# A change to a kernel

A Trainium2 kernel in raw Bass. Each change is traced through the code before it is run; then its result is given, and at the end why.

## The inputs

From the reference program:

~~~python
D_MODEL = 1024
BATCH = 1
SEQ = 512
DEPTH = 1
HG_HEADS = 4
HG_KDIM = 128
HG_VDIM = 128
HG_WIDTH = HG_HEADS * HG_VDIM
HG_FDIM = HG_HEADS * HG_KDIM
HG_CHUNK = 64
ATT_HEADS = 4
ATT_HEAD_DIM = 128
ATT_WIDTH = ATT_HEADS * ATT_HEAD_DIM
IDX_HEADS = 8
IDX_DIM = 64
INDEX_TOPK_MAX = 256
QUERY_BLOCK = 128
D_MIX = HG_WIDTH + ATT_WIDTH
ROPE_THETA = 500000.0
ROPE_FRACTION = 4
D_FF = -(-8 * D_MODEL // (3 * 256)) * 256
N_MOD = 6
EPS = 1e-6
IN_SIZES = (HG_FDIM, HG_FDIM, HG_WIDTH, HG_WIDTH,
            ATT_WIDTH, ATT_WIDTH, ATT_WIDTH,
            IDX_HEADS * IDX_DIM, IDX_DIM, IDX_HEADS)
D_IN = sum(IN_SIZES)
kernel_name = "hymba_hgrn2_dsa_block"
_drawn_inputs = setup_inputs
def setup_inputs(seed: int = 0) -> dict:
    key = jax.random.key(seed)
    ks = jax.random.split(key, 20)
    nrm = lambda k, shape, s: jax.random.normal(k, shape, jnp.float32) * s
    gain = lambda k, shape: 1.0 + 0.02 * jax.random.normal(k, shape, jnp.float32)
    x = nrm(ks[0], (BATCH, SEQ, D_MODEL), 1.0)
    c = nrm(ks[1], (BATCH, D_MODEL), 1.0)
    positions = (jnp.arange(SEQ, dtype=jnp.int32)[None, :]
                 + jax.random.randint(ks[2], (BATCH, 1), 0, 4096, dtype=jnp.int32))
    return {
        "x": x,
        "c": c,
        "positions": positions,
        "w_ada": nrm(ks[3], (DEPTH, D_MODEL, N_MOD * D_MODEL), 0.5 * D_MODEL ** -0.5),
        "b_ada": nrm(ks[4], (DEPTH, N_MOD * D_MODEL), 0.01),
        "norm_pre_mix": gain(ks[5], (DEPTH, D_MODEL)),
        "norm_post_mix": gain(ks[6], (DEPTH, D_MODEL)),
        "norm_pre_ffn": gain(ks[7], (DEPTH, D_MODEL)),
        "norm_post_ffn": gain(ks[8], (DEPTH, D_MODEL)),
        "w_in": nrm(ks[9], (DEPTH, D_MODEL, D_IN), D_MODEL ** -0.5),
        "hgrn_lower_bound": nrm(ks[10], (DEPTH + 1, HG_FDIM), 1.0),
        "hgrn_out_norm": gain(ks[11], (DEPTH, HG_WIDTH)),
        "idx_k_norm_w": gain(ks[12], (DEPTH, IDX_DIM)),
        "idx_k_norm_b": nrm(ks[13], (DEPTH, IDX_DIM), 0.02),
        "w_out": nrm(ks[14], (DEPTH, D_MIX, D_MODEL), D_MIX ** -0.5),
        "w_ffn_in": nrm(ks[15], (DEPTH, D_MODEL, 2 * D_FF), D_MODEL ** -0.5),
        "w_ffn_out": nrm(ks[16], (DEPTH, D_FF, D_MODEL), D_FF ** -0.5),
    }
def setup_inputs(seed=0):
    import zlib
    import numpy as np
    out = dict(_drawn_inputs(seed))
    spreads = {}
    factors = {'b_ada': 3.092,
     'norm_pre_mix': 4.832,
     'norm_post_mix': 8.0,
     'norm_pre_ffn': 22.583,
     'norm_post_ffn': 35.699,
     'hgrn_out_norm': 8.0,
     'idx_k_norm_w': 8.0,
     'idx_k_norm_b': 8.0}
    for name, (base, spread) in spreads.items():
        noise = np.random.default_rng([zlib.crc32(name.encode()), seed]).standard_normal(out[name].shape)
        drawn = base * np.exp(spread * noise) if base else spread * noise
        out[name] = __import__('jax').numpy.asarray(drawn.astype(out[name].dtype))
    for name, factor in factors.items():
        out[name] = (out[name] * factor).astype(out[name].dtype)
    return out
~~~

## The kernel

This version passes the check below. Parts that the changes do not touch are left out, as marked.

~~~python
from contextlib import ExitStack
import numpy as np
import concourse.bass as bass
from concourse import mybir
P = 128
D_MODEL = 1024
SEQ = 512
HG_HEADS = 4
ATT_HEADS = 4
HEAD = 128
IDX_HEADS = 8
IDX_DIM = 64
# ... lines 13 to 16 left out
KT = D_MODEL // P
TT = SEQ // P
# ... lines 19 to 21 left out
IK_COLS = IDX_DIM + IDX_HEADS
D_IN = COL_IK + IK_COLS
G_IDX, G_HG, G_ATT, G_OUT, G_FIN, G_FOUT = 0, 5, 21, 33, 41, 85
N_GROUPS = G_FOUT + FT
U_HG, U_ATT, U_OUT, U_FIN, U_FOUT = (1, 1, 1, 2), (5, 5, 5), (9, 9, 9, 6), (11, 11, 11, 8), (22, 22, 22, 19)
ADA_ON_VE, ADA_ON_POOL = (6, 8, 10, 12, 14, 15), (5, 7, 9, 11, 13)
# ... lines 28 to 34 left out
def build(nc, x, c, positions, w_ada, b_ada, norm_pre_mix, norm_post_mix, norm_pre_ffn, norm_post_ffn, w_in,
# ... lines 36 to 40 left out
    with ctx:
# ... lines 42 to 53 left out
        bias = sb("bias", 1280)
        rope = sb("rope", 2048)
        adaw = [sb(f"adaw{s}", 1024) for s in range(2)]
        ada_part = sb("ada_part", 4 * P)
        gate_ffn = sb("gate_ffn", D_MODEL)
        masks = sb("masks", 7 * P)
        ident = sb("ident", P)
        ones = sb("ones", P)
# ... lines 62 to 72 left out
        hg_par = sb("hg_par", 3 * HG_HEADS)
        hp, hp_out = sb("hp", 2), sb("hp_out", 1)
        lb_diff = sb("lb_diff", HG_HEADS)
# ... lines 76 to 79 left out
        mx, nmx, rs, ri = sb("mx", TT), sb("nmx", TT), sb("rs", TT), sb("ri", TT)
        def part(t, at, n=SEQ):
            return t[:, at:at + n]
        f_, q_sig, q_raw, g_sig, g_raw, q_f, k_b, tot, i_t, i_tok, o_sq, o_rstd, o_n = (
            part(act, n * SEQ) for n in range(13))
        att_hg = act[:, 13 * SEQ:13 * SEQ + 2560]
        at_diag = att_hg.rearrange("p (c x) -> p c x", x=SEQ + P)[:, :, 0:P]
        xn = part(act, 0, TT * D_MODEL)
        h32 = [part(act, n) for n in (4096, 4608, 9728, 10752)]
        junk = part(act, 5120, 1024)
        y_tmp = [part(act, 6144), part(act, 6656)]
        diag = part(act, 0, 2048)
        ang = [part(act, 7168 + SEQ * n) for n in range(4)]
        pos_i = part(act, 9216)
        pos, turn_fix = part(act, 5120), part(act, 5632)
        f_w, g_w = part(act, 9216), part(act, 9728)
        xr = part(res, 0, TT * D_MODEL)
        iq = part(res, 0, 2048)
        ik, ikw, r_tmp = part(res, 2048), part(res, 2560), part(res, 3072)
        relu = [part(res, 3584), part(res, 4096)]
        r_tmp2 = part(res, 4608)
        pt = part(res, 0, 2048)
        aq, ak, av, av_tok = part(res, 2048), part(res, 2560), part(res, 3072), part(res, 3584)
        p_off = [4096, 4224, 4480, 4864]
        probs = [part(res, p_off[t], P * (t + 1)) for t in range(TT)]
        gate_mix = part(score, 0, 1024)
        s_off = [None, 0, 256, 640]
        b_off = [0, 128, 384, 768]
# ... lines 108 to 113 stand in the diff
                                                       (res, 4096), (act, 6144), (gate_ffn, 0))])
        ps = [ctx.enter_context(nc.psum_tensor(f"ps{b}", [P, SEQ], f32)) for b in range(8)]
        const_step, consts = sem("const_step"), sem("consts")
        prm_loaded, pos_loaded = sem("prm_loaded"), sem("pos_loaded")
        x_loaded = [sem(f"x_loaded{t}") for t in range(TT)]
        start_loaded = [sem(f"start_loaded{n}") for n in range(START_ADA)]
# ... lines 120 to 123 left out
        ada_used, mod_ok, scale_ok = sem("ada_used"), sem("mod_ok"), sem("scale_ok")
        ada_step, ada_sum = sem("ada_step"), sem("ada_sum")
        ada_start, ada_first, ada_late = sem("ada_start"), sem("ada_first"), sem("ada_late")
        w_loaded = [sem(f"w_loaded{s}") for s in range(4)]
        hi_ok, lo_ok, group_done = sem("hi_ok"), sem("lo_ok"), sem("group_done")
# ... lines 129 to 145 left out
        a_raw, a_swap, a_t, a_rope, v_mm, v_ok = (sem(n) for n in ("a_raw", "a_swap", "a_t", "a_rope", "v_mm", "v_ok"))
        lg_mm, lg_ok, nm_ok, exp_ok, ri_ok, p_ok, pt_mm, pt_ok, pv_mm, att_out = (sem(n) for n in (
            "lg_mm", "lg_ok", "nm_ok", "exp_ok", "ri_ok", "p_ok", "pt_mm", "pt_ok", "pv_mm", "att_out"))
        raw_taken, tile_done, yb_ok = sem("raw_taken"), sem("tile_done"), sem("yb_ok")
        gc_ok, diag_ok, gate_mm, gate_ok = sem("gc_ok"), sem("diag_ok"), sem("gate_mm"), sem("gate_ok")
        xs_hi, xs_ok = sem("xs_hi"), sem("xs_ok")
# ... lines 152 to 159 left out
        def _(sp):
# ... lines 161 to 171 left out
            def load_cols(src, col, n, slot):
                sp.dma_start(w_raw[slot][:, 0:KT * n].rearrange("p (k n) -> p k n", k=KT),
                             src[0].rearrange("(k p) n -> p k n", p=P)[:, :, ds(col, n)]).then_inc(w_loaded[slot], 16)
            def load_rows(src, k, slot):
                sp.dma_start(w_raw[slot][:, :], src[0][ds(k * P, P), :]).then_inc(w_loaded[slot], 16)
            for n in range(4):
                load_cols(w_in, COL_IQ + n * P, P, idx_slot(n)[0])
            sp.wait_ge(lo_ok, 1)
            load_cols(w_in, COL_IK, IK_COLS, 3)
            hg_cols = (COL_F, COL_Q, COL_I, COL_G)
            def load_hg(h, j):
                wait_apart(lo_ok, h * 4 + (j + 2))
                load_cols(w_in, h * P + hg_cols[j], P, j)
            def load_att(h, j):
                wait_apart(lo_ok, h * 3 + (19 + j))
                load_cols(w_in, h * P + (COL_AQ, COL_AK, COL_AV)[j], P, j)
            def load_out(k, free):
                wait_apart(lo_ok, free)
                load_rows(w_out, k, k % 4)
            def load_ada(col, c):
                sp.dma_start(adaw[c % 2][:, :].rearrange("p (k n) -> p k n", k=KT),
                             ada_cols(col)).then_inc(ada_loaded[c % 2], 16)
            def load_gates_ada(s, c):
                if isinstance(s, int) and s == 0 and c < 2:
                    sp.wait_ge(ada_used, START_ADA)
                else:
                    wait_apart(ada_step, s * 16 + (4 * c - 4))
                load_ada(s * 2 + ((16, 17, 40, 41)[c]), c)
            def load_norm_ada(h, pair):
                if isinstance(h, int) and h == 1 and pair == 0:
                    sp.wait_ge(ada_step, 16 * HG_HEADS + 16)
                else:
                    wait_apart(ada_late, h * 32 + (16 * pair - 32))
                for c in range(2):
                    load_ada(h * 4 + (24 + 2 * pair + c), c)
            def load_first_norm_ada(c):
                sp.wait_ge(ada_step, 16 * HG_HEADS + 4 * c - 4)
# ... lines 209 to 215 left out
            with sp.Fori(0, 2) as s:
# ... lines 217 to 228 left out
            load_att(0, 0)
            load_gates_ada(3, 0)
            load_att(0, 1)
            load_gates_ada(3, 1)
            load_att(0, 2)
            load_gates_ada(3, 2)
            load_gates_ada(3, 3)
            load_att(1, 0)
            load_first_norm_ada(0)
            load_att(1, 1)
            load_first_norm_ada(1)
            load_att(1, 2)
            load_first_norm_ada(2)
            load_att(2, 0)
# ... lines 243 to 257 stand in the diff
            load_out(3, 33)
            load_out(4, 34)
            for k in range(5, KT):
                load_out(k, 30 + k)
            sp.wait_ge(att_out, ATT_HEADS)
            for t in range(TT):
                sp.dma_start(xr[:, t * D_MODEL:(t + 1) * D_MODEL], x[0, t * P:(t + 1) * P, :]).then_inc(x_again, 16)
            with sp.Fori(0, FT // 2) as i:
                for u, (tile, half) in enumerate(((0, 0), (0, 1), (1, 0), (1, 1))):
                    wait_apart(lo_ok, i * 4 + (G_FIN - 3 + u))
                    load_cols(w_ffn_in, i * 256 + (half * D_FF + tile * P), P, u)
            with sp.Fori(0, FT // 4) as i:
                for u in range(4):
                    wait_apart(lo_ok, i * 4 + (G_FOUT - 3 + u))
                    load_rows(w_ffn_out, i * 4 + u, u)
            for k in range(FT // 4 * 4, FT):
                sp.wait_ge(lo_ok, G_FOUT - 3 + k)
# ... lines 275 to 280 left out
        def _(pool):
# ... lines 282 to 286 left out
            step(pool.memset(ones[:, :], 1.0))
            step(pool.memset(eps[:, :], EPS))
            step(pool.affine_select(out=ident[:, :], in_=ones[:, :], compare_op=ALU.is_equal, fill=0.0, base=0,
                                    pattern=[[-1, P]], channel_multiplier=1))
            for half in range(2):
                step(pool.tensor_copy(dup[0:IDX_DIM, half * IDX_DIM:(half + 1) * IDX_DIM],
                                      ident[0:IDX_DIM, 0:IDX_DIM]))
            step(pool.memset(swap_head[:, :], 0.0))
            for lo in range(2):
                step(pool.affine_select(out=swap_head[:, 16 * lo:16 * lo + 16], in_=swap_head[:, 16 * lo:16 * lo + 16],
                                        compare_op=ALU.not_equal, fill=1.0, base=0 if lo else -16,
                                        pattern=[[-1, 16]], channel_multiplier=1))
            step(pool.memset(swap_idx[:, :], 0.0))
            for lo in range(2):
                v = swap_idx[:, :].rearrange("p (b n) -> p b n", b=2)[:, :, 8 * lo:8 * lo + 8]
                step(pool.affine_select(out=v, in_=v, compare_op=ALU.not_equal, fill=1.0, base=0 if lo else -8,
                                        pattern=[[-IDX_DIM, 2], [-1, 8]], channel_multiplier=1))
            step(pool.memset(bias_t[0], 0.0))
            step(pool.affine_select(out=bias_t[0], in_=bias_t[0], compare_op=ALU.is_ge, fill=NEG, base=0,
                                    pattern=[[-1, P]], channel_multiplier=1))
            for n in range(7):
# ... lines 308 to 312 left out
                step(pool.affine_select(out=m, in_=m, compare_op=ALU.is_ge, fill=0.0, base=0,
                                        pattern=[[-2 * h, nb], [0, 2 * h]], channel_multiplier=1))
                step(pool.affine_select(out=m, in_=m, compare_op=ALU.is_ge, fill=0.0, base=h - 1,
                                        pattern=[[2 * h, nb], [0, 2 * h]], channel_multiplier=-1))
            pool.memset(top8[:, :], 0.0).then_inc(consts, 1)
            def split_lo(g, slot, n=1024):
                pool.wait_ge(hi_ok, g + 1)
                pool.tensor_tensor(w_lo[slot][:, 0:n], w_raw[slot][:, 0:n], w_hi[slot][:, 0:n].bitcast(f32),
                                   ALU.subtract).then_inc(lo_ok, 1)
# ... lines 322 to 324 left out
            def ada_column(s, c):
                wait_apart(ada_loaded[c % 2], s * 32 + (c // 2 * 16 + 16))
                if c == 0 and not (isinstance(s, int) and s == 0):
                    wait_apart(ada_sum, s)
                ada_product(adaw[c % 2], ada_part[:, c * P:(c + 1) * P], ada_step, s * 16 + 4 * c)
# ... lines 330 to 341 left out
            for n in range(5):
                split_lo(n, idx_slot(n)[0], KT * IK_COLS if n == 4 else 1024)
            split_lo(G_HG, 0)
            split_lo(G_HG + 1, 1)
            def stage_hg(h):
                for j, slot in enumerate((2, 3, 0, 1)):
                    split_lo(h * 4 + (G_HG + 2 + j), slot)
                    ada_column(h, j)
            def stage_att(h):
                for j, slot in enumerate((2, 0, 1)):
                    split_lo(h * 3 + (G_ATT + 2 + j), slot)
            for j, slot in enumerate((2, 3, 0, 1)):
                split_lo(G_HG + 2 + j, slot)
            for c in range(4):
                ada_column(0, c)
            with pool.Fori(1, HG_HEADS) as h:
                stage_hg(h)
            for j, slot in enumerate((2, 0, 1)):
                split_lo(G_ATT + 2 + j, slot)
                ada_column(HG_HEADS, j)
            ada_column(HG_HEADS, 3)
            with pool.Fori(1, ATT_HEADS) as h:
                stage_att(h)
            def split_x_lo(k):
                pool.wait_ge(xs_hi, k + 1)
# ... lines 367 to 376 stand in the diff
                for u in range(4):
                    split_lo(i * 4 + (G_FIN + u), u)
            with pool.Fori(0, FT // 4) as i:
                for u in range(4):
                    split_lo(i * 4 + (G_FOUT + u), u)
            for k in range(FT // 4 * 4, FT):
                split_lo(G_FOUT + k, k % 4)
        @block.scalar
        def _(sc):
            def split_hi(slot, use, free, n=1024):
                sc.wait_ge(w_loaded[slot], use * 16 + 16)
                if free is not None:
                    sc.wait_ge(group_done, free)
# ... lines 390 to 392 left out
            for at, src, n in rows:
                sc.dma_start(prm_rows[at:at + n, :], src.rearrange("o (n p) -> (o n) p", p=P)).then_inc(prm_loaded, 16)
# ... lines 395 to 404 left out
            def row_stats(seen, t):
# ... lines 406 to 413 left out
                sc.activation(junk, xr[:, t * D_MODEL:(t + 1) * D_MODEL], ACT.Square,
                              accum_out=ss[:, t:t + 1]).then_inc(ss_ok, 1)
                sc.wait_ge(ss_ok, n + 1)
                sc.activation(rstd[:, t:t + 1], ss[:, t:t + 1], ACT.Ln, scale=1.0 / D_MODEL,
                              bias=eps[:, :]).then_inc(ln_ok, 1)
                sc.wait_ge(ln_ok, n + 1)
                sc.activation(rstd[:, t:t + 1], rstd[:, t:t + 1], ACT.Exp, scale=-0.5).then_inc(rstd_ok, 1)
            def norm_hi(seen, shift_at, scale_cols):
                for k in range(0, KT, 2):
# ... lines 423 to 426 left out
                    sc.activation(h32[(k + 1) % 4], ps[k + 1][:, :], ACT.Identity, scale=scale_cols[:, k + 1:k + 2],
                                  bias=mod[:, shift_at + k + 1:shift_at + k + 2]).then_inc(h32_odd, 1)
# ... lines 429 to 443 left out
            for n in range(5):
                rows = IK_COLS if n == 4 else P
                sc.wait_ge(group_done, n + 1)
# ... lines 447 to 460 left out
            sc.activation(relu[1][0:IDX_DIM, :], ps[6][0:IDX_DIM, :], ACT.Ln, scale=1.0 / IDX_DIM,
                          bias=eps[0:IDX_DIM, :]).then_inc(ikln, 1)
            sc.wait_ge(ikln, 1)
            sc.activation(relu[1][0:IDX_DIM, :], relu[1][0:IDX_DIM, :], ACT.Exp, scale=-0.5).then_inc(ikr_ok, 1)
            def hg_f(hh):
                sc.wait_ge(group_done, hh * 4 + (G_HG + 1))
# ... lines 467 to 470 left out
            def hg_q(hh):
                sc.wait_ge(group_done, hh * 4 + (G_HG + 2))
# ... lines 473 to 475 left out
            def hg_i(hh):
                sc.wait_ge(group_done, hh * 4 + (G_HG + 3))
                sc.activation(i_t, ps[1][:, :], ACT.Copy).then_inc(i_raw, 1)
                split_hi(0, hh + (U_HG[0] + 1), hh * 4 + 6)
            def hg_g(hh):
                sc.wait_ge(group_done, hh * 4 + (G_HG + 4))
# ... lines 482 to 491 left out
            def att_raw(h, js=(0, 1, 2)):
                for j, dst in ((j, (aq, ak, av)[j]) for j in js):
                    sc.wait_ge(group_done, h * 3 + (G_ATT + j + 1))
                    sc.activation(dst, ps[(1, 0, 1)[j]][:, :], ACT.Copy).then_inc(a_raw, 1)
                    if j == 0:
                        split_hi(2, h + U_ATT[2], h * 3 + 21)
                    else:
                        split_hi(j - 1, h + (U_ATT[j - 1] + 1), h * 3 + (G_ATT + j))
            def hg_body(h, last):
                sc.wait_ge(iv_mm, h + 1)
                sc.activation(i_tok, ps[6][:, :], ACT.Copy).then_inc(iv_ok, 1)
                if last:
                    att_raw(0, (0, 1))
# ... lines 505 to 511 left out
                if last:
                    att_raw(0, (2,))
# ... lines 514 to 517 left out
                sc.activation(o_rstd, ps[4][:, :], ACT.Ln, scale=1.0 / HEAD, bias=eps[:, :]).then_inc(oln_ok, 1)
                sc.wait_ge(oln_ok, h + 1)
                sc.activation(o_rstd, o_rstd, ACT.Exp, scale=-0.5).then_inc(ors_ok, 1)
            sc.wait_ge(wt_mm, 1)
            sc.activation(w_tok[:, :], ps[7][:, 0:IDX_HEADS * TT], ACT.Copy,
                          scale=float(IDX_HEADS ** -0.5 * IDX_DIM ** -0.5)).then_inc(wt_ok, 1)
# ... lines 524 to 538 left out
            with sc.Fori(0, HG_HEADS - 1) as h:
                hg_body(h, False)
            hg_body(HG_HEADS - 1, True)
            def split_x_hi(k):
                sc.activation(h_hi[:, k * SEQ:(k + 1) * SEQ], mix[:, k * SEQ:(k + 1) * SEQ], ACT.Copy).then_inc(xs_hi, 1)
            def att_body(h, last):
                sc.wait_ge(v_mm, h + 1)
                sc.activation(av_tok, ps[6][:, :], ACT.Copy).then_inc(v_ok, 1)
                def put_pt(t):
                    sc.wait_ge(pt_mm, h * 4 + (t + 1))
                    sc.activation(pt.rearrange("p (s t) -> p s t", s=TT)[:, 0:t + 1, t * P:(t + 1) * P],
# ... lines 550 to 575 stand in the diff
                if k == KT - 1:
                    sc.wait_ge(att_out, ATT_HEADS)
                split_x_hi(k)
            def y_stats(seen, t):
                if t < TT - 1:
                    sc.wait_ge(tile_done, (TT - 1) * seen + t + 1)
                else:
                    sc.wait_ge(group_done, (G_FIN, N_GROUPS)[seen])
                for b in (2 * t, 2 * t + 1):
# ... lines 585 to 588 left out
                    sc.activation(junk[:, (b % 2) * SEQ:(b % 2 + 1) * SEQ], ps[b][:, :], ACT.Square,
                                  accum_out=ss[:, 8 + b:9 + b]).then_inc(ysq_ok, 1)
                n = TT * seen + t
                sc.wait_ge(ysq_ok, 2 * n + 2)
                sc.activation(ss[:, 4 + t:5 + t], ss[:, 8 + 2 * t:9 + 2 * t], ACT.Identity, scale=1.0 / D_MODEL,
                              bias=eps[:, :]).then_inc(yb_ok, 1)
                sc.wait_ge(yb_ok, n + 1)
                sc.activation(rstd[:, 4 + t:5 + t], ss[:, 9 + 2 * t:10 + 2 * t], ACT.Ln, scale=1.0 / D_MODEL,
                              bias=ss[:, 4 + t:5 + t]).then_inc(yln_ok, 1)
                sc.wait_ge(yln_ok, n + 1)
                sc.activation(rstd[:, 4 + t:5 + t], rstd[:, 4 + t:5 + t], ACT.Exp, scale=-0.5).then_inc(yrs_ok, 1)
            for k in range(4, KT):
                split_hi(k % 4, U_OUT[k % 4] + 1, G_OUT + k - 3)
# ... lines 602 to 610 left out
            with sc.Fori(0, FT // 2) as i:
                for u in range(4):
                    if u % 2 == 0:
                        sc.wait_ge(group_done, i * 4 + (G_FIN + u + 1))
# ... lines 615 to 620 left out
            with sc.Fori(0, FT // 4) as i:
# ... lines 622 to 626 left out
        def _(ve):
# ... lines 628 to 641 left out
            c1 = float(np.float32(6.28125))
            c2 = float(np.float32(np.round((two_pi - c1) * 2 ** 20) / 2 ** 20))
            c3 = float(np.float32(two_pi - c1 - c2))
# ... lines 645 to 689 left out
            def ada_pair(cols, dsts, counter, done):
                for k in range(KT):
                    for n, (w, dst) in enumerate(zip(cols, dsts)):
                        ck = silu_c[:, k:k + 1]
                        if k == 0:
                            ins = V.tensor_scalar(dst, w[:, 0:P], ck, None, ALU.mult)
                        else:
                            wait_apart(counter, done + (2 * k + n - 1))
                            ins = V.scalar_tensor_tensor(out=dst, in0=w[:, k * P:(k + 1) * P], scalar=ck, in1=dst,
                                                         op0=ALU.mult, op1=ALU.add)
                        ins.then_inc(counter, 1)
            ve.wait_ge(silu_ok, 1)
            for n in range(0, len(ADA_ON_VE), 2):
                pair = ADA_ON_VE[n:n + 2]
# ... lines 704 to 720 left out
            def rotate(dst, partner, cos, sin, n, t1, t2):
                V.tensor_tensor(t1, dst, cos, ALU.mult)
                V.tensor_tensor(t2, partner, sin, ALU.mult).then_inc(idx_t, 1)
# ... lines 724 to 764 left out
            def head_tail(h):
# ... lines 766 to 769 left out
                ve.wait_ge(hp_ok, h * 2 + (2 if isinstance(h, int) and h == HG_HEADS - 1 else 3))
# ... lines 771 to 773 left out
            def hg_body(h):
# ... lines 775 to 786 left out
                ve.wait_ge(hp_ok, 1 if isinstance(h, int) and h == 0 else h * 2)
# ... lines 788 to 791 left out
                V.scalar_tensor_tensor(out=q_f, in0=q_raw, scalar=float(HEAD ** -0.5), in1=q_sig, op0=ALU.mult,
                                       op1=ALU.mult).then_inc(lvl_ready, 1)
                t_off = 0
                src = f_w
                for st in range(LEVELS):
# ... lines 797 to 800 left out
                    elif st < LEVELS - 1:
# ... lines 802 to 804 left out
                        tv = src.rearrange("p (b two) -> p b two", two=2)
# ... lines 806 to 813 left out
                        src, t_off = nxt, t_off + nb
# ... lines 815 to 818 left out
                    if st == 0:
                        V.tensor_tensor(at_diag, pv, ident[:, None, :].to_broadcast([P, TT, P]),
                                        ALU.mult).then_inc(lvl_out, 1)
                    elif st < 8:
# ... lines 823 to 825 left out
                    if st == 1:
                        if not (isinstance(h, int) and h == 0):
# ... lines 828 to 838 left out
            with ve.Fori(1, HG_HEADS - 1) as h:
                hg_body(h)
            hg_body(HG_HEADS - 1)
            def adaln_set(h):
                ve.wait_ge(ada_sum, h + (HG_HEADS + 1))
                V.tensor_tensor(mod[:, ds(h * 4 + 24, 4)], ps[5][:, 0:4], prm[:, ds(h * 4 + 24, 4)],
                                ALU.add).then_inc(mod_ok, 1)
# ... lines 846 to 857 stand in the diff
                    if n:
                        ve.wait_ge(a_rope, h * 2 + n)
                    V.tensor_tensor(f_w[rot, :], dst[rot, :], cos_h[rot, :], ALU.mult)
# ... lines 861 to 868 stand in the diff
                        V.tensor_scalar(bias_t[t], sc_t[t], TAKEN / 2, NEG, ALU.is_gt, ALU.mult).then_inc(bias_ok, 1)
                    ve.wait_ge(bias_ok, TT - 1)
                def normalise(t):
                    ve.wait_ge(exp_ok, h * 4 + (t + 1))
                    V.reciprocal(ri[:, t:t + 1], rs[:, t:t + 1]).then_inc(ri_ok, 1)
                    ve.wait_ge(ri_ok, h * 4 + (t + 1))
                    V.tensor_scalar(probs[t], probs[t], ri[:, t:t + 1], None, ALU.mult).then_inc(p_ok, 1)
                for t in range(TT):
                    wait_apart(lg_mm, h * 4 + (t + 1))
                    V.tensor_tensor_reduce(out=probs[t], in0=ps[2 + t % 2][:, 0:P * (t + 1)], in1=bias_t[t], scale=1.0,
                                           scalar=TAKEN, op0=ALU.add, op1=ALU.max,
                                           accum_out=mx[:, t:t + 1]).then_inc(lg_ok, 1)
                    ve.wait_ge(lg_ok, h * 4 + (t + 1))
                    V.tensor_scalar(nmx[:, t:t + 1], mx[:, t:t + 1], float(-HEAD ** -0.5), None,
                                    ALU.mult).then_inc(nm_ok, 1)
# ... lines 884 to 889 stand in the diff
                    V.tensor_tensor(gate_cols[:, KT:2 * KT], mod[:, 40:48], prm[:, C_POST_FFN:C_POST_FFN + KT],
                                    ALU.mult).then_inc(gc_ok, 1)
                    ve.wait_ge(gc_ok, 1)
                    ve.wait_ge(hg_out, HG_HEADS)
                    for n in range(2 * KT):
                        V.tensor_scalar(diag[:, n * P:(n + 1) * P], ident[:, :], gate_cols[:, n:n + 1], None,
# ... lines 896 to 906 stand in the diff
            def post_norm(seen, t, gate):
                ve.wait_ge(yrs_ok, TT * seen + t + 1)
                for b in (2 * t, 2 * t + 1):
                    n = 8 * seen + b
                    if n >= 2:
                        ve.wait_ge(res_ok, n - 1)
# ... lines 913 to 928 left out
            with ve.Fori(0, FT // 2) as i:
                for v in range(2):
                    ve.wait_ge(silu_done[v], i + 1)
                    ve.wait_ge(group_done, i * 4 + (G_FIN + 2 * v + 2))
                    V.tensor_tensor(act[:, ds(i * 2 * SEQ + v * SEQ, SEQ)], silu_g[v], ps[2 * v + 1][:, :],
                                    ALU.mult).then_inc(act_ok[v], 1)
            def split_act(k, slot):
                at = slice(slot * SEQ, (slot + 1) * SEQ)
                ve.wait_ge(group_done, k + (G_FOUT - 3))
                V.tensor_copy(h_hi[:, at], act[:, ds(k * SEQ, SEQ)]).then_inc(xs_hi, 1)
                ve.wait_ge(xs_hi, k + (KT + 1))
                V.tensor_tensor(h_lo[:, at], act[:, ds(k * SEQ, SEQ)], h_hi[:, at].bitcast(f32),
                                ALU.subtract).then_inc(xs_ok, 1)
            for v in range(2):
                ve.wait_ge(act_ok[v], FT // 2)
            ve.wait_ge(group_done, G_FOUT)
            with ve.Fori(0, FT // 4) as i:
# ... lines 946 to 952 left out
        def _(te):
            mm = nc.tensor.matmul
            def feature_step(k, slot, bank, rows=P):
# ... lines 956 to 958 left out
                for n, (a, b) in enumerate(((wh, hh), (wh, hl), (wl, hh))):
                    last = mm(ps[bank][0:rows, :], a, b, start=(k == 0 and n == 0), stop=(k == KT - 1 and n == 2))
                if k == KT - 1:
                    last.then_inc(group_done, 1)
            def feature_group(g, slot, bank, rows=P, h_count=None):
                te.wait_ge(lo_ok, g + 1)
# ... lines 965 to 968 left out
            def row_tile(slot, x_slot, t, first=False, last_one=False):
                at = x_slot * SEQ + t * P
                xh, xl = h_hi[:, at:at + P], h_lo[:, at:at + P]
                for b in range(2):
                    wh, wl = (w[slot][:, b * SEQ:(b + 1) * SEQ] for w in (w_hi, w_lo))
                    for n, (a, w) in enumerate(((xh, wh), (xh, wl), (xl, wh))):
                        last = mm(ps[2 * t + b][:, :], a, w, start=(first and n == 0), stop=(last_one and n == 2))
                return last
            def row_group(g, slot, x_slot, count, first=False):
                te.wait_ge(lo_ok, g + 1)
                te.wait_ge(xs_ok, count)
                for t in range(TT):
                    last = row_tile(slot, x_slot, t, first)
                last.then_inc(group_done, 1)
            def last_rows(g0, slots, x_slots, count):
                for t in range(TT):
                    for n in range(4):
                        if t == 0:
                            te.wait_ge(lo_ok, g0 + n + 1)
                            te.wait_ge(xs_ok, count + n + 1)
                        last = row_tile(slots[n], x_slots[n], t, last_one=(n == 3))
                        if t == TT - 1:
                            last.then_inc(group_done, 1)
                        elif n == 3:
                            last.then_inc(tile_done, 1)
            te.wait_ge(prm_loaded, 16 * 8)
            te.wait_ge(const_step, 3)
            nc.tensor.transpose(ps[6][:, 0:N_PRM], prm_rows[0:N_PRM, :], ident[0:N_PRM, 0:N_PRM]).then_inc(prm_mm, 1)
            te.wait_ge(silu_ok, 1)
            def transpose_tile(k, t):
                return nc.tensor.transpose(ps[k][:, t * P:(t + 1) * P],
                                           xn[:, t * D_MODEL + k * P:t * D_MODEL + (k + 1) * P], ident[:, :])
            own = [n for n in range(START_ADA) if n not in ADA_ON_VE and n not in ADA_ON_POOL]
            for i, n in enumerate(own + sorted(ADA_ON_VE + ADA_ON_POOL)):
                if i == len(own):
                    te.wait_ge(prm_ok, 1)
                    te.wait_ge(xn_ok, TT)
                    for k in range(KT - 1):
                        for t in range(TT):
                            last = transpose_tile(k, t)
                        last.then_inc(xt_mm, 1)
                if i >= len(own):
# ... lines 1011 to 1014 left out
                    mm(ps[7][:, n:n + 1], start_slot[n % len(start_slot)][:, 0:P], ones[:, 0:1], start=True,
# ... lines 1016 to 1018 left out
                for k in range(KT):
                    last = mm(ps[7][:, n:n + 1], start_slot[n % len(start_slot)][:, k * P:(k + 1) * P], silu_c[:, k:k + 1],
                              start=(k == 0), stop=(k == KT - 1))
                last.then_inc(ada_used, 1)
            te.wait_ge(mod_ok, 1)
            for t in range(TT):
                last = transpose_tile(KT - 1, t)
            last.then_inc(xt_mm, 1)
            def idx_partner(n):
# ... lines 1028 to 1030 left out
                mm(ps[6][:, :], swap_idx[:, :], iq[:, n * SEQ:(n + 1) * SEQ], start=True,
# ... lines 1032 to 1038 left out
            def hg_project(hh, start, end):
                for j, k in ((s // KT, s % KT) for s in range(start, end)):
                    if k == 0:
                        te.wait_ge(lo_ok, hh * 4 + (G_HG + j + 1))
                        if j >= 2:
                            te.wait_ge((f_sig, q_ok)[j - 2], hh + 1)
                        elif isinstance(hh, int) and hh == 0:
                            te.wait_ge(acc_free[1 - j], 2 + j)
                        else:
                            te.wait_ge((i_raw, g_ok)[j], hh)
                    feature_step(k, j, 1 - j % 2)
            def att_project(h, start, end):
                for j, k in ((s // KT, s % KT) for s in range(start, end)):
                    if k == 0:
# ... lines 1053 to 1064 stand in the diff
            for t in range(TT):
                last = mm(ps[7][:, t * IDX_HEADS:(t + 1) * IDX_HEADS], ikw[IDX_DIM:IK_COLS, t * P:(t + 1) * P],
                          ident[IDX_DIM:IK_COLS, IDX_DIM:IK_COLS], start=True, stop=True)
            last.then_inc(wt_mm, 1)
            te.wait_ge(idx_ok, 4)
            mm(ps[6][kd, :], ones[kd, kd], ikw[kd, :], start=True, stop=True).then_inc(ikm_mm, 1)
# ... lines 1071 to 1073 left out
            mm(ps[6][kd, :], ones[kd, kd], relu[0][kd, :], start=True, stop=True).then_inc(ikv_mm, 1)
            hg_project(0, 8, 16)
            te.wait_ge(ikn_ok, 1)
            mm(ps[6][kd, :], swap_idx[kd, kd], r_tmp[kd, :], start=True, stop=True).then_inc(idx_swap, 1)
            hg_project(0, 16, 20)
            te.wait_ge(idx_ok, 5)
            mm(ps[6][:, :], dup[kd, :], r_tmp[kd, :], start=True, stop=True).then_inc(ikd_mm, 1)
# ... lines 1081 to 1083 left out
            for t in range(1, TT):
                for h in range(IDX_HEADS):
# ... lines 1086 to 1088 left out
                    mm(ps[2 + n % 4][:, 0:P * (t + 1)], iq[rows, (h // 2) * SEQ + t * P:(h // 2) * SEQ + (t + 1) * P],
# ... lines 1090 to 1092 left out
            def hg_body(h, last_head):
                def level(st):
# ... lines 1095 to 1098 left out
                    if st < 8:
                        for t in range(TT):
                            tt = slice(t * P, (t + 1) * P)
                            last = mm(bank[:, tt], k_b[:, tt], q_f[:, tt], start=True, stop=True)
                    elif st == 8:
                        for b in range(2):
                            last = mm(bank[:, b * P:(b + 1) * P], k_b[:, 2 * b * P:(2 * b + 1) * P],
                                      q_f[:, (2 * b + 1) * P:(2 * b + 2) * P], start=True, stop=True)
                    else:
                        for b in range(2):
                            last = mm(bank[:, b * 2 * P:(b + 1) * 2 * P], k_b[:, b * P:(b + 1) * P],
                                      q_f[:, 2 * P:4 * P], start=True, stop=True)
                    last.then_inc(lvl_mm, 1)
                def project(n):
                    if last_head:
                        att_project(0, n * 24 // 32, (n + 3 if n < 27 else n + 2) * 24 // 32)
                    else:
                        hg_project(h + 1, n, n + 3 if n < 27 else n + 2)
                te.wait_ge(i_raw, h + 1)
                for t in range(TT):
                    last = nc.tensor.transpose(ps[6][:, t * P:(t + 1) * P], i_t[:, t * P:(t + 1) * P], ident[:, :])
                last.then_inc(iv_mm, 1)
                project(0)
                for st in range(8):
# ... lines 1123 to 1129 stand in the diff
                level(9)
                project(29)
                te.wait_ge(iv_ok, h + 1)
                te.wait_ge(lvl_out, h * 8 + 8)
                te.wait_ge(outer_out, h * 2 + 2)
                for s in range(TT):
                    last = mm(ps[7][:, s * P:SEQ], i_tok[:, s * P:(s + 1) * P], att_hg[:, s * SEQ + s * P:(s + 1) * SEQ],
                              start=(s == 0), stop=(s == TT - 1))
                last.then_inc(o_mm, 1)
                if last_head:
                    att_project(0, 23, 24)
                else:
                    hg_project(h + 1, 31, 32)
                te.wait_ge(osq_ok, h + 1)
                mm(ps[4][:, :], ones[:, :], o_sq, start=True, stop=True).then_inc(oss_mm, 1)
# ... lines 1145 to 1151 stand in the diff
                        te.wait_ge(a_rope, h * 2 + n)
                    te.sem_inc(te_waits, 1)
                    mm(ps[6][0:32, :], swap_head[:, :], src[0:32, :], start=True, stop=True).then_inc(a_swap, 1)
                def logits(t):
                    if t >= 2:
# ... lines 1157 to 1212 stand in the diff
                for t in range(TT - 1):
                    transpose_tile(k, t)
            te.wait_ge(xn_ok, 2 * TT)
            for k in range(KT):
                for t in range(TT - 1 if k < KT - 2 else 0, TT):
                    last = transpose_tile(k, t)
                last.then_inc(xt_mm, 1)
            def fin_pass(i, first):
                for u in range(4):
                    if not first:
                        te.wait_ge(act_ok[u // 2], i)
                    feature_group(i * 4 + (G_FIN + u), u, u, h_count=KT if first and u == 0 else None)
            fin_pass(0, True)
            with te.Fori(1, FT // 2) as i:
# ... lines 1227 to 1229 left out
            for k in range(4):
                row_group(G_FOUT + k, k, k, KT + k + 1, k == 0)
            full = (FT - 4) // 4
            with te.Fori(1, full) as i:
                for u in range(4):
                    row_group(i * 4 + (G_FOUT + u), u, u, i * 4 + (KT + u + 1))
            for k in range(4 * full, FT - 4):
                row_group(G_FOUT + k, k % 4, k % 4, KT + k + 1)
# ... lines 1238 to 1240 left out
def rope_constants():
    rc = np.zeros((P, 4), np.float32)
    rc[:, 1] = rc[:, 3] = 1.0
    for at, dim in ((0, HEAD), (2, IDX_DIM)):
# ... lines 1245 to 1265 left out
~~~

## The check

Each version is built for the chip and then run in the instruction-level simulator with its race detector on. The run must end, and the outputs must be finite and agree with the reference within bounds. A version can fail by a data race, a semaphore race, a deadlock, NaN or inf, wrong values, a read of memory that it has not written, or a refusal by the build. The simulator fills memory that was never written with NaN and refuses most reads of bytes that still belong to an earlier tile.

## Change 1, to the kernel above

~~~diff
--- before.py
+++ after.py
@@ -108,6 +108,7 @@
         sc_t = [None] + [part(score, s_off[t], P * (t + 1)) for t in range(1, TT)]
         bias_t = [part(bias, b_off[t], P * (t + 1)) for t in range(TT)]
         cos_h, sin_h, cos_i, sin_i = (part(rope, n * SEQ) for n in range(4))
+        late_part = part(act, 3072)
         silu_g = [part(adaw[0], 0), part(adaw[0], SEQ)]
         start_slot = ([part(mix, n * 1024, 1024) for n in range(4)] +
                       [part(t, at, 1024) for t, at in ((adaw[0], 0), (adaw[1], 0), (act, 9728), (score, 0), (bias, P),
@@ -243,15 +244,15 @@
             load_first_norm_ada(3)
             load_att(2, 1)
             load_norm_ada(1, 0)
+            load_att(2, 2)
             load_norm_ada(1, 1)
+            load_att(3, 0)
             load_norm_ada(2, 0)
-            load_att(2, 2)
-            load_att(3, 0)
             load_att(3, 1)
+            load_att(3, 2)
             load_norm_ada(2, 1)
+            load_out(0, 31)
             load_norm_ada(3, 0)
-            load_att(3, 2)
-            load_out(0, 31)
             load_out(1, 32)
             load_norm_ada(3, 1)
             load_out(2, 33)
@@ -367,10 +368,10 @@
                 part_k = slice(k * SEQ, (k + 1) * SEQ)
                 pool.tensor_tensor(h_lo[:, part_k], mix[:, part_k], h_hi[:, part_k].bitcast(f32),
                                    ALU.subtract).then_inc(xs_ok, 1)
-            split_lo(G_OUT + 2, 2)
-            split_lo(G_OUT + 3, 3)
             for k in range(KT):
                 split_x_lo(k)
+                if k < 2:
+                    split_lo(G_OUT + 2 + k, 2 + k)
             for k in range(4, KT):
                 split_lo(G_OUT + k, k % 4)
             with pool.Fori(0, FT // 2) as i:
@@ -550,26 +551,30 @@
                                   ps[4 + t % 2][:, 0:P * (t + 1)].rearrange("p (s t) -> p s t", s=t + 1),
                                   ACT.Copy).then_inc(pt_ok, 1)
                 for t in range(TT):
-                    sc.wait_ge(nm_ok, h * 4 + (t + 1))
-                    sc.activation(probs[t], probs[t], ACT.Exp, bias=nmx[:, t:t + 1], scale=float(HEAD ** -0.5),
-                                  accum_out=rs[:, t:t + 1]).then_inc(exp_ok, 1)
-                    if t >= 2:
-                        put_pt(t - 2)
                     if last:
                         split_x_hi(t)
                         if t < 2:
                             split_hi(2 + t, U_OUT[2 + t], G_OUT)
+                    sc.wait_ge(nm_ok, h * 4 + (t + 1))
+                    sc.activation(probs[t], probs[t], ACT.Exp, bias=nmx[:, t:t + 1], scale=float(HEAD ** -0.5),
+                                  accum_out=rs[:, t:t + 1]).then_inc(exp_ok, 1)
+                    if t == 1 and not last:
+                        att_raw(h + 1, (0,))
+                    if t >= 2:
+                        put_pt(t - 2)
+                if not last:
+                    att_raw(h + 1, (1,))
                 put_pt(2)
                 put_pt(3)
+                if not last:
+                    att_raw(h + 1, (2,))
             att_body(0, False)
             for n in range(4):
                 sc.wait_ge(gate_mm, 4 * n + 4)
                 sc.activation((gate_mix if n < 2 else gate_ffn)[:, (n % 2) * SEQ:(n % 2 + 1) * SEQ], ps[(2, 3, 4, 6)[n]][:, :],
                               ACT.Copy).then_inc(gate_ok, 1)
             with sc.Fori(1, ATT_HEADS - 1) as h:
-                att_raw(h)
                 att_body(h, False)
-            att_raw(ATT_HEADS - 1)
             sc.wait_ge(att_out, ATT_HEADS - 1)
             att_body(ATT_HEADS - 1, True)
             for k in range(4, KT):
@@ -846,12 +851,9 @@
             def late_ada(h, pair):
                 for c in range(2):
                     wait_apart(ada_loaded[c], h * 32 + (HG_HEADS * 32 + 16 * pair + 16))
-                ada_pair([adaw[c] for c in range(2)], [ada_part[:, (2 * pair + c) * P:(2 * pair + c + 1) * P]
+                ada_pair([adaw[c] for c in range(2)], [late_part[:, (2 * pair + c) * P:(2 * pair + c + 1) * P]
                                                        for c in range(2)], ada_late, h * 32 + (16 * pair - 32))
-            def att_body(h, first):
-                if not first:
-                    late_ada(h, 0)
-                    late_ada(h, 1)
+            def att_body(h, first, last):
                 rot = slice(0, 32)
                 for n, dst in enumerate((aq, ak)):
                     ve.wait_ge(a_swap, h * 2 + (n + 1))
@@ -861,8 +863,9 @@
                     V.tensor_tensor(tot[rot, :], ps[6][rot, :], sin_h[rot, :], ALU.mult).then_inc(a_t, 1)
                     ve.wait_ge(a_t, h * 2 + (n + 1))
                     V.tensor_tensor(dst[rot, :], f_w[rot, :], tot[rot, :], ALU.add).then_inc(a_rope, 1)
+                if not first:
+                    adaln_set(h)
                 if first:
-                    adaln_set(h)
                     head_tail(HG_HEADS - 1)
                     ve.wait_ge(top_rep, HG_HEADS * 12)
                     for t in range(1, TT):
@@ -884,6 +887,8 @@
                     if t:
                         normalise(t - 1)
                 normalise(TT - 1)
+                if not last:
+                    late_ada(h + 1, 0)
                 if first:
                     ve.wait_ge(mod_ok, 5)
                     V.tensor_tensor(gate_cols[:, 0:KT], mod[:, 16:24], prm[:, C_POST_MIX:C_POST_MIX + KT], ALU.mult)
@@ -896,11 +901,14 @@
                                         ALU.mult).then_inc(diag_ok, 1)
                 ve.wait_ge(pv_mm, h * 4 + 4)
                 V.tensor_copy(mix[:, ds(h * SEQ + HG_HEADS * SEQ, SEQ)], ps[7][:, :]).then_inc(att_out, 1)
-                if not first:
+                if first:
                     adaln_set(h)
-            att_body(0, True)
-            with ve.Fori(1, ATT_HEADS) as h:
-                att_body(h, False)
+                if not last:
+                    late_ada(h + 1, 1)
+            att_body(0, True, False)
+            with ve.Fori(1, ATT_HEADS - 1) as h:
+                att_body(h, False, False)
+            att_body(ATT_HEADS - 1, False, True)
             ve.wait_ge(mod_ok, 1 + HG_HEADS + ATT_HEADS)
             V.scalar_tensor_tensor(out=scale_ffn[:, :], in0=mod[:, 32:40], scalar=1.0,
                                    in1=prm[:, C_PRE_FFN:C_PRE_FFN + KT], op0=ALU.add, op1=ALU.mult).then_inc(scale_ok, 1)
@@ -1053,12 +1061,12 @@
                         te.wait_ge(lo_ok, h * 3 + (G_ATT + j + 1))
                         if isinstance(h, int) and h == 0:
                             te.wait_ge((i_raw, g_ok, a_raw)[j], (HG_HEADS, HG_HEADS, 1)[j])
-                        elif j == 2:
-                            te.wait_ge(a_raw, h * 3 + 1)
+                        elif j != 1:
+                            te.wait_ge(a_raw, h * 3 + j // 2)
                     feature_step(k, j, 1 - j % 2)
-            def ada_sums():
+            def ada_sums(src):
                 for c in range(4):
-                    last = mm(ps[5][:, c:c + 1], ada_part[:, c * P:(c + 1) * P], ones[:, 0:1], start=True, stop=True)
+                    last = mm(ps[5][:, c:c + 1], src[:, c * P:(c + 1) * P], ones[:, 0:1], start=True, stop=True)
                 last.then_inc(ada_sum, 1)
             kd = slice(0, IDX_DIM)
             te.wait_ge(acc_free[0], 3)
@@ -1123,7 +1131,7 @@
                     level(st)
                     if st == 1:
                         te.wait_ge(ada_step, h * 16 + 16)
-                        ada_sums()
+                        ada_sums(ada_part)
                     project(3 + 3 * st)
                 level(8)
                 project(27)
@@ -1145,7 +1153,7 @@
             with te.Fori(0, HG_HEADS - 1) as h:
                 hg_body(h, False)
             hg_body(HG_HEADS - 1, True)
-            def att_body(h):
+            def att_body(h, first, last):
                 def partner(n, src):
                     te.wait_ge(a_raw, h * 3 + (n + 1))
                     if n:
@@ -1157,56 +1165,69 @@
                         te.wait_ge(lg_ok, h * 4 + (t - 1))
                     mm(ps[2 + t % 2][:, 0:P * (t + 1)], aq[:, t * P:(t + 1) * P], ak[:, 0:P * (t + 1)], start=True,
                        stop=True).then_inc(lg_mm, 1)
-                if isinstance(h, int):
-                    partner(0, aq)
-                    te.wait_ge(ada_step, 16 * HG_HEADS + 16)
-                    ada_sums()
-                    partner(1, ak)
-                else:
-                    att_project(h, 0, 16)
+                def fill(start, end):
+                    if not last:
+                        att_project(h + 1, start, end)
+                def out_fill(k):
+                    if last:
+                        te.wait_ge(lo_ok, G_OUT + k + 1)
+                        te.wait_ge(xs_ok, k + 1)
+                        row_tile(k, k, 0, first=(k == 0))
+                if not first:
                     te.wait_ge(gate_ok, 4)
-                    partner(0, aq)
-                    att_project(h, 16, 20)
-                    partner(1, ak)
-                    att_project(h, 20, 24)
+                partner(0, aq)
+                te.wait_ge(a_raw, h * 3 + 3)
+                if not first:
+                    te.wait_ge(ada_late, h * 32)
+                    ada_sums(late_part)
+                fill(0, 2)
+                partner(1, ak)
+                fill(2, 5)
                 te.wait_ge(a_rope, h * 2 + 2)
                 logits(0)
                 logits(1)
-                te.wait_ge(a_raw, h * 3 + 3)
                 for t in range(TT):
-                    last = nc.tensor.transpose(ps[6][:, t * P:(t + 1) * P], av[:, t * P:(t + 1) * P], ident[:, :])
-                last.then_inc(v_mm, 1)
+                    last_mm = nc.tensor.transpose(ps[6][:, t * P:(t + 1) * P], av[:, t * P:(t + 1) * P], ident[:, :])
+                last_mm.then_inc(v_mm, 1)
                 logits(2)
                 logits(3)
+                fill(5, 8)
                 for t in range(TT):
+                    fill(8 + 3 * t, 11 + 3 * t)
+                    if t < 3:
+                        out_fill(t)
                     te.wait_ge(p_ok, h * 4 + (t + 1))
                     if t >= 2:
                         te.wait_ge(pt_ok, h * 4 + (t - 1))
                     for s in range(t + 1):
-                        last = nc.tensor.transpose(ps[4 + t % 2][:, s * P:(s + 1) * P], probs[t][:, s * P:(s + 1) * P],
-                                                   ident[:, :])
-                    last.then_inc(pt_mm, 1)
+                        last_mm = nc.tensor.transpose(ps[4 + t % 2][:, s * P:(s + 1) * P],
+                                                      probs[t][:, s * P:(s + 1) * P], ident[:, :])
+                    last_mm.then_inc(pt_mm, 1)
+                fill(20, 24)
+                out_fill(3)
                 te.wait_ge(v_ok, h + 1)
                 for t in range(TT):
                     te.wait_ge(pt_ok, h * 4 + (t + 1))
                     for s in range(t + 1):
-                        last = mm(ps[7][:, t * P:(t + 1) * P], av_tok[:, s * P:(s + 1) * P],
-                                  pt[:, s * SEQ + t * P:s * SEQ + (t + 1) * P], start=(s == 0), stop=(s == t))
-                    last.then_inc(pv_mm, 1)
-                if not isinstance(h, int):
-                    te.wait_ge(ada_late, h * 32)
-                    ada_sums()
-            att_body(0)
+                        last_mm = mm(ps[7][:, t * P:(t + 1) * P], av_tok[:, s * P:(s + 1) * P],
+                                     pt[:, s * SEQ + t * P:s * SEQ + (t + 1) * P], start=(s == 0), stop=(s == t))
+                    last_mm.then_inc(pv_mm, 1)
+            att_body(0, True, False)
+            te.wait_ge(ada_step, 16 * HG_HEADS + 16)
+            ada_sums(ada_part)
             te.wait_ge(diag_ok, 16)
             for n in range(16):
-                mm(ps[(2, 3, 4, 6)[n // 4]][:, (n % 4) * P:(n % 4 + 1) * P], ones[:, :], diag[:, n * P:(n + 1) * P], start=True,
-                   stop=True).then_inc(gate_mm, 1)
-            with te.Fori(1, ATT_HEADS) as h:
-                att_body(h)
+                mm(ps[(2, 3, 4, 6)[n // 4]][:, (n % 4) * P:(n % 4 + 1) * P], ones[:, :], diag[:, n * P:(n + 1) * P],
+                   start=True, stop=True).then_inc(gate_mm, 1)
+            with te.Fori(1, ATT_HEADS - 1) as h:
+                att_body(h, False, False)
+            att_body(ATT_HEADS - 1, False, True)
             te.wait_ge(att_out, ATT_HEADS)
             te.wait_ge(mod_ok, 1 + HG_HEADS + ATT_HEADS)
             for k in range(4):
-                row_group(G_OUT + k, k, k, k + 1, k == 0)
+                for t in range(1, TT):
+                    last = row_tile(k, k, t, first=(k == 0))
+                last.then_inc(group_done, 1)
             last_rows(G_OUT + 4, range(4), range(4, 8), 4)
             te.wait_ge(xn_ok, 2 * TT - 1)
             for k in range(KT - 2):
~~~

### Trace

1. The hunks, in order.
- Names: `late_part = part(act, 3072)`, columns 3072..3583 of `act`.
- SP: reorders `load_att`, `load_norm_ada` and `load_out`.
- Pool: the lo splits of groups 35 and 36 move between the `split_x_lo(k)` calls.
- ScalarE: `att_raw(h+1, …)` moves inside head h; the last head puts `split_x_hi` before the exp.
- VectorE: `late_ada` writes `late_part` and runs a head earlier; `adaln_set` moves (head 0 to its end, others after rope).
- TensorE: `att_project(h+1)` is spread through head h; `ada_sums(src)` moves; tile 0 of output groups 0..3 runs inside head 3; the later loop does tiles 1..3.

2. What else lives in `late_part`? Columns 3072..3583 are slice 6 of the HGRN list, `k_b`; `tot`, which rope writes, starts at 3584, and `diag` ends at 2048. `k_b` is last read by `level(9)` of HGRN head 3. `late_ada(1, 0)` runs after `normalise(3)` of head 0, behind `lg_mm` 4, which TensorE raises after that level. The Trainium skill's TensorE page states that matmuls start and complete in program order, so the read has ended.

3. Is `late_part` rewritten while `ada_sums` reads it? In head 1, TensorE waits `ada_late` 32 and sums, giving `ada_sum` 6. VectorE's `adaln_set(1)` waits `h + (HG_HEADS + 1)` = 6, and `late_ada(2, 0)` comes later on the same queue. Head 3 waits 96 and sums to 8. Counting `ada_sum`: four HGRN sums, the fifth after `att_body(0)`, then 6, 7, 8; each matches its `adaln_set`.

4. Bank `ps[5]`. Head 0's sum follows PV, which waited `pt_ok` 4, so `put_pt(3)` has left the bank. Could head 1's sum overwrite it before `adaln_set(0)` reads it? `ada_late` 32 comes from `late_ada(1, 1)`, placed after `adaln_set(0)` on VectorE, a strict FIFO with 16 instructions between. Within head h, the t=1 transpose into `ps[5]` waits `p_ok` 4h+2, behind `adaln_set(h)` on VectorE. After head 3, `mod_ok` 9 covers it: 1+4+4.

5. Can `mod_ok` 5 still be met with `adaln_set(0)` later? The final wait on `1 + HG_HEADS + ATT_HEADS` accounts for one start increment and four HGRN sets before it. The gate columns use 16..23 and 40..47, exactly sets 0..3 of `load_gates_ada`. The fifth set holds 24..27, which gates do not use. The HGRN set lines are left out; the counts agree.

6. Projection banks. For head 1 inside head 0, j=0 writes `ps[1]` after `a_raw` 3 (head 0's av copied). j=1 writes `ps[0]`, whose ak copy was `a_raw` 2, already covered by the j=0 wait. j=2 writes `ps[1]` after `a_raw` 4. For a middle trip, h=1, these are 6 and 7. The general form `h * 3 + j // 2` gives them.

7. Are `aq`, `ak`, `av` overwritten too early? `att_raw(h+1, (0,))` waits `group_done` 3h+25, raised at step 7 in `fill(5, 8)`, after `logits(0..3)` on TensorE. The logits waited `a_rope` 2h+2, so VectorE's rope has ended too. `ak` waits step 15, `av` step 23; the `av` transposes were issued before both. `av_tok` for the next head waits `v_mm`, behind PV. No overlap remains.

8. Bank `ps[6]`: partner(0) of head h+1 follows PV, which waited `v_ok` h+1; for h+1=1 `gate_ok` 4 also covers the gate copy. partner(1) waits `a_rope` 2h+1; the v transposes wait 2h+2.

9. Deadlock in head 0. TensorE steps 0..7 need `lo_ok` 25: hi came from `att_raw(0, (0, 1))`, lo follows Pool's `ada_column(4,0)`. Step 8 needs 26, hi from `att_raw(0, (2,))`. Step 16, at t=2, needs 27, hi from `att_raw(1, (0,))`, which ScalarE reaches after exp 1. That exp needs `nm_ok` 2, independent of step 16. `pt_ok` 1 at t=2 follows exp 2, which needs logits 2. Step 15 falls at t=2 and precedes the ScalarE wait for `ak`; step 23 follows the t=3 transposes, and ScalarE's `put_pt(2)`, `put_pt(3)` before `av` need only those.

10. SP order, with its waits: att(2,1) 26; norm(1,0) `ada_step` 80; att(2,2) 27; norm(1,1) `ada_late` 16; att(3,0) 28; norm(2,0) 32; att(3,1) 29; att(3,2) 30; norm(2,1) 48; out0 31; norm(3,0) 64; out1 32; norm(3,1) 80. Head 0's `late_ada(1,1)` needs norm(1,1), behind `lo_ok` 27, already met by step 16's own wait. Head 1's `late_ada(2,1)` sits behind `lo_ok` 30, whose hi comes from `att_raw(2, (0,))` earlier in head 1. Head 2's `att_raw(3, (1,))` needs out0, behind `ada_late` 48, met at the end of head 1. `att_raw(3, (2,))` needs out1, behind 64, also head 1. Head 2's `late_ada(3,1)` needs `lo_ok` 32, with hi from head 1. No cycle.

11. DMA counts: `late_ada(1,0)` waits 32+128+16=176 per slot; four gate sets give 128, first norm 32, this load 16. Each reload waits for the consuming `ada_late`, so the two loads are never in flight on one semaphore.

12. Last head. `split_x_hi(0)` overwrites `h_hi`, the projection operand. `att_out` 3 precedes it, behind head 2's PV, after its `fill(20, 24)`. `out_fill(0)` needs `lo_ok` 34 and `xs_ok` 1; `out_fill(1)` needs 35 and 2; Pool reaches these in the order x0, 35, x1, 36, x2. Its hi inputs come from ScalarE at t=0 and t=1, before exps 0 and 1 respectively. `out_fill(2)` needs `split_x_hi(2)` after exp 1, whose logits were already issued. `out_fill(3)` needs `xs_ok` 4, after `put_pt(0)`, whose `pt_mm` precedes. Nothing circular.

13. Accumulation: `ps[0]`, `ps[1]` start at k=0 and take k=0..3, then `last_rows`. Their earlier readers ended by `a_raw` 12, waited at the top. Tiles 1..3 start in `ps[2..7]` after `att_out` 4 and `mod_ok` 9. `group_done` still rises once per k, so `split_hi` at 34 frees a slot whose tile 0 was issued earlier still. The rename to `last_mm` keeps the parameter `last` intact for `fill` and `out_fill`.

14. Weighing: buffers, banks, counters and queue orders all close. `wait_apart`, the `te_waits` declaration and some HGRN lines are left out; that is the residual doubt. The riskiest new access is ScalarE's early copy into `aq`, closed by `sc.wait_ge(group_done, h * 3 + (G_ATT + j + 1))` behind the logits. The forecast is a pass.

Verdict before the run: it passes the check (chance of passing: 86 in 100).

### Result

The version passed the check.

## Why change 1 passed

A near version failed with a data race:

~~~text
PsumBankConflict: PSUM bank conflict (core 0): PE WRITE(ps5) and the earlier DVE READ(ps5) both use PSUM bank 5, partitions 0-31, and nothing orders them: the earlier instruction is DVE instruction #491 and engine PE is only synchronized with DVE instructions through #490.
Prior Instruction I-2787 : DVE TensorTensor wait:S[ada_sum]>=5 out=[dt.float32@mod_set+24:[[48, 128], [1, 4]]] in=[dt.float32@ps5_set:[[512, 128], [1, 4]], dt.float32@prm_set+24:[[100, 128], [1, 4]]] op=AluOpType.add  update:S[mod_ok]++1
[cut]
~~~

From that version to this one:

~~~diff
--- before.py
+++ after.py
@@ -902,8 +902,8 @@
                 ve.wait_ge(pv_mm, h * 4 + 4)
                 V.tensor_copy(mix[:, ds(h * SEQ + HG_HEADS * SEQ, SEQ)], ps[7][:, :]).then_inc(att_out, 1)
+                if first:
+                    adaln_set(h)
                 if not last:
                     late_ada(h + 1, 1)
-                if first:
-                    adaln_set(h)
             att_body(0, True, False)
             with ve.Fori(1, ATT_HEADS - 1) as h:
~~~

The easiest place to break was PSUM bank 5 between heads 0 and 1. `ada_sums(late_part)` in TensorE's head 1 overwrites `ps[5]` columns 0..3, and the wait that must cover the earlier read of that bank is `te.wait_ge(ada_late, h * 32)`, which at h=1 means 32. The 16 products of `late_ada(1, 1)` raise that count from 16 to 32. This version puts `adaln_set(h)` for head 0 before `late_ada(h + 1, 1)`, so its read of `ps[5]` lies ahead of the increment that TensorE waits for.

The near version has the two calls the other way round. There `ada_late` reaches 32 before `adaln_set(0)` has read the bank. The message shows this: the DVE TensorTensor waiting on `ada_sum>=5`, writing mod columns 24..27, is #491, and PE is synchronized only through #490, likely the last product of `late_ada(1, 1)`.

The deciding rule is the code's queue order together with the message: a wait on a compute instruction's increment covers that instruction and the compute instructions that precede it on its queue. The Trainium skill's PSUM page says VectorE's queue is strict FIFO, and that a TensorE write meeting another engine's read in one bank and quadrant raises an error.

Heads 1 and 2 need no such swap, because `adaln_set(h)` already follows rope, ahead of both `late_ada` calls.

On a chip. No chip run of this version is shown, and a pass in the simulator leaves that open.

The trace in hindsight. The forecast was right. Step 4 decided it: it asked exactly the question of the near version and closed it by the place of `adaln_set(0)` before `late_ada(1, 1)`.

Step 12 is false in "Pool reaches these in the order x0, 35, x1, 36, x2". As `lo_ok` counts, which the sentence refers to, 35 comes from group 34 and precedes x0. The counts raised after x0 and x1 are 36 and 37, from groups 35 and 36. The absence of a cycle still holds.

Step 4's "behind `adaln_set(h)` on VectorE" holds for heads 1 to 3 only. In head 0 the set comes near the end, before `late_ada(1, 1)`, and the bank is safe there because the sum that it reads follows that head's transposes on TensorE. In step 11 the load for `late_ada(1, 0)` waits `ada_step` 80, as step 10 lists, and only the later norm loads wait `ada_late`.

The other recounted values agree: 176 in step 11, the `ada_late` thresholds 16 to 80 in step 10, `a_raw` 3, 4, 6, 7 and 12.

Step 5 relied on left-out set lines. The pass settles step 14's doubt over `wait_apart` and `te_waits` for the simulator only.

To carry over. When a producer is moved a head earlier and its counter becomes the guard for reusing a PSUM bank, check that the last read of that bank stands before the counting increment on the reader's own queue, including in the peeled first trip.
